# A change to a kernel

A Trainium2 kernel in raw Bass. Each change is traced through the code before it is run; then its result is given, and at the end why.

## The inputs

From the reference program:

~~~python
D_MODEL = 1024
BATCH = 1
SEQ = 1024
DEPTH = 2
RG_WIDTH = D_MODEL // 2
RG_BLOCKS = 8
RG_BLOCK = RG_WIDTH // RG_BLOCKS
CONV_WIDTH = 4
RG_C = 8.0
GLA_HEADS = 4
GLA_VDIM = D_MODEL // 2
GLA_KDIM = GLA_VDIM // 2
GLA_HK = GLA_KDIM // GLA_HEADS
GLA_HV = GLA_VDIM // GLA_HEADS
GLA_LOWRANK = 16
GLA_GATE_TAU = 16.0
GLA_CHUNK = 64
EVEN_IN = 2 * RG_WIDTH + 2 * GLA_KDIM + 2 * GLA_VDIM + GLA_LOWRANK
MIX_WIDTH = RG_WIDTH + GLA_VDIM
FOX_HEADS = 16
FOX_HD = D_MODEL // FOX_HEADS
FOX_BLOCK = 128
ODD_IN = 4 * D_MODEL + FOX_HEADS
D_FF = 4 * D_MODEL
N_EVEN = (DEPTH + 1) // 2
N_ODD = DEPTH // 2
ALPHA = (2 * DEPTH) ** 0.25
BETA = (8 * DEPTH) ** -0.25
LN_EPS = 1e-5
RMS_EPS = 1e-6
DEPTH_2 = 1
D_MIX = D_MODEL
D_A = D_MIX // 2
D_B = D_MIX - D_A
HEADS_A = 4
HEAD_DIM_A = D_A // HEADS_A
HEADS_B = 8
CHUNK = 128
CONV_B_WIDTH = 31
D_FF_2 = 2816
CONV_F_WIDTH = 3
D_IN = 2 * D_A + 2 * D_B
DEEPNORM_ALPHA = (2.0 * DEPTH_2) ** 0.25
_first_inputs = second_inputs
def setup_inputs(seed=0):
    out = dict(first_inputs(seed))
    for name, value in second_inputs(seed + 1).items():
        if name != "x":
            out[name + "_2"] = value
    return out
def setup_inputs(seed=0):
    import zlib
    import numpy as np
    out = dict(_drawn_inputs(seed))
    spreads = {}
    factors = {'ev_conv_b': 2.803,
     'ev_rg_ba': 44.453,
     'ev_rg_bx': 31.743,
     'ev_gla_w_up': 2.748,
     'ev_gla_b_up': 8.0,
     'ev_gla_norm_g': 6.141,
     'od_b_f': 32.28,
     'od_q_norm_g': 8.0,
     'od_k_norm_g': 8.0,
     'mlp_b1': 3.722,
     'mlp_b2': 2.675,
     'ln1_g_2': 2.69}
    for name, (base, spread) in spreads.items():
        noise = np.random.default_rng([zlib.crc32(name.encode()), seed]).standard_normal(out[name].shape)
        drawn = base * np.exp(spread * noise) if base else spread * noise
        out[name] = __import__('jax').numpy.asarray(drawn.astype(out[name].dtype))
    for name, factor in factors.items():
        out[name] = (out[name] * factor).astype(out[name].dtype)
    return out
~~~

## The kernel

This version passes the check below. Parts that the changes do not touch are left out, as marked.

~~~python
from contextlib import ExitStack, contextmanager
import numpy as np
import concourse.bass as bass
from concourse import mybir
F32 = mybir.dt.float32
F32R = mybir.dt.float32r
ALU = mybir.AluOpType
ACT = mybir.ActivationFunctionType
P = 128
D = 1024
SEQ = 1024
HALF = 512
# ... lines 13 to 27 left out
class Tally:
# ... lines 29 to 36 left out
    def wait_at(self, k):
        v = self.n + self.j + k
        if self.it is None:
            if v > 0:
                self.eng.wait_ge(self.sem, v)
        elif self.per == 0:
            if v > 0:
                self.eng.wait_ge(self.sem, v)
        else:
            assert v > 0, (self.sem, v)
            self.eng.wait_ge(self.sem, self.it * self.per + v)
# ... lines 48 to 84 left out
class Plan:
# ... lines 86 to 89 left out
        self.after = {}
        self.raw_last = {}
    def add(self, name, count, tiles, items, lead=0):
# ... lines 93 to 96 left out
        if items == 0:
            ph["first"] = []
            for j, (_, last, slot, _) in enumerate(tiles):
# ... lines 100 to 102 left out
                elif slot == 0:
# ... lines 104 to 120 left out
        for j, (_, last, slot, _) in enumerate(tiles):
# ... lines 122 to 163 left out
FF_DOWN = D_FF2 // P // 2
FF_SLOT = {"p1": (0, 0), "p2": (0, 1), "p6": (1, 0), "p5": (3, 0), "p7": (2, 0), "p3": (2, 1), "p4": (3, 1)}
FF_ORDER = ("p1", "p2", "p6", "p5", "p7", "p3", "p4")
FF_NTH = {name: i + 1 for i, name in enumerate(FF_ORDER)}
FF_RES = 16
FF_HALVES = [(j, h) for j in range(FF_DOWN - 2) for h in range(2)]
FF_HALVES += [(FF_DOWN - 2 + j, h) for h in range(2) for j in range(2)]
# ... lines 171 to 184 left out
BY_BLOCK = [[(4 * h + t, m) for t in range(4) for m in range(2)] for h in range(2)]
BY_COLUMN = [[(4 * h + t, m) for m in range(2) for t in range(4)] for h in range(2)]
OUT_UNITS = BY_BLOCK[0] + BY_BLOCK[1]
def odd_step(p, i):
# ... lines 189 to 191 left out
    elif i >= 5:
        units = [] if p == 6 else [("o", p, j) for j in (8 + 2 * (i - 5), 9 + 2 * (i - 5))]
    elif p == 0:
# ... lines 195 to 215 left out
for _i, _key in enumerate(OD_LAST):
    OD_BANK.append((0, 1, 5, 6, 7)[_i % 5] if _i < 10 else (0, 1, 5)[_i % 3])
    OD_USES.append(_key)
OD_AT = {key: i for i, key in enumerate(OD_USES)}
OD_FREED = {}
for _key in OD_USES:
    _sem = "od_wd" if _key[0] == "o" else "od_wa"
# ... lines 223 to 242 left out
SP_AT = {key: i for i, key in enumerate(SP_ITEMS)}
SP_A = {key: i for i, key in enumerate([k for k in SP_ITEMS if k[0] in "buv"])}
# ... lines 245 to 278 left out
EV_AT = {key: i for i, key in enumerate(EV_ITEMS)}
EV_A = {key: i for i, key in enumerate([k for k in EV_ITEMS if k[0] in ("x", "y", "ga", "gx", "z", "zu", "q", "k", "v", "g", "o")])}
T_AT = {key: i for i, key in enumerate(transposition_order())}
T_BANK, T_BEFORE = [], []
for _i, _key in enumerate(transposition_order()):
# ... lines 284 to 286 left out
    elif _key[:2] == ("d", 0):
        T_BANK.append(4 + _key[2] % 2)
    elif _key[:2] in (("c", 1), ("d", 1)):
# ... lines 290 to 293 left out
def build(nc, A, out):
    ctx = ExitStack()
    with ctx:
        base = 16512
        end = nc.sbuf_usable_end
        def at(name, shape, offset, dt=F32):
# ... lines 300 to 311 left out
        def small(name, shape, dt=F32):
# ... lines 313 to 346 left out
        def S(name):
            name = PAST[name][0] if name in PAST else name
            if name not in sems:
                sems[name] = ctx.enter_context(nc.semaphore(name))
            return sems[name]
# ... lines 352 to 383 left out
        def tile_t(w, k0, starts):
            w_ = 256 // len(starts)
            return lambda it, r: [(view3(r, 4)[:, :, i * w_:(i + 1) * w_],
                                   w.rearrange("(k p) m -> p k m", p=P)[:, k0:k0 + 4, bass.ds(s(it), w_)])
                                  for i, s in enumerate(starts)]
# ... lines 389 to 523 left out
        FSH = [at(f"FSH{i}", [P, 2, SEQ], a, F32R) for i, a in enumerate((f0 + 16 * KB, u0))]
        FSL = [at(f"FSL{i}", [P, 2, SEQ], a + 8 * KB, F32R) for i, a in enumerate((f0 + 16 * KB, u0))]
# ... lines 526 to 555 left out
        OO = [at(f"OO{i}", [P, HALF], a) for i, a in enumerate((e0 + 50 * KB, e0 + 52 * KB, e0 + 58 * KB, top + 6 * KB))]
# ... lines 557 to 564 left out
        HCH, HCL, WCH, WCL = ([at(f"{n}{r}", [P, HALF], ring_at[r] + 2 * KB * i, F32R) for r in range(4)]
                              for i, n in enumerate(("HCH", "HCL", "WCH", "WCL")))
# ... lines 567 to 601 left out
        VR, NMR = (at(n, [P, 16], s0 + 64640 + 64 * i) for i, n in enumerate(("VR", "NMR")))
        LBR, LBN = (at(n, [P, 4], s0 + 64768 + 32 * i) for i, n in enumerate(("LBR", "LBN")))
        BSX = [at(f"BSX{i}", [P, P], a) for i, a in enumerate((names["BLK"], names["MASKA"], names["IDENTR"], s0 + 64832))]
# ... lines 605 to 615 left out
        def _(pe):
# ... lines 617 to 631 left out
            def three(out, parts, signal=None):
                for i, (wh, wl, xh, xl) in enumerate(parts):
# ... lines 634 to 671 left out
            def out_item(b, tb, mh, parts, signal=None):
                o = PS[:, b * HALF:(b + 1) * HALF]
                x = slice((tb % 4) * P, (tb % 4 + 1) * P)
                for i, (wh, wl, xh, xl) in enumerate(parts):
# ... lines 676 to 679 left out
            def out_rows(rows, halves=(0, 1), between=None):
                for h in halves:
                    for i, (tb, mh) in enumerate(BY_BLOCK[h]):
# ... lines 683 to 687 left out
            def t_bank(key):
# ... lines 689 to 692 left out
                elif before is not None:
# ... lines 694 to 719 left out
            def ada_columns(sums, col, b=7):
                ada_sum.take()
                for i, s in enumerate(sums):
# ... lines 723 to 741 left out
            def seven_products(last_up):
# ... lines 743 to 774 left out
                with rounds(pe, ROUNDS_S - 1, (w1, 2), (a_free, 4), (d_free, 28), (wc, 7), (hc, 7)):
                    for i, (m, h) in enumerate(QUARTERS):
# ... lines 777 to 779 left out
            def mlp(l):
# ... lines 781 to 790 left out
                def down(quad, h, first, take=0):
                    banks = []
                    for q in range(2):
                        if first:
                            h_ready.take(2)
                        if take:
                            w_ready.take(take)
                        for j, (tb, mh) in enumerate(quad):
                            if q == 0:
                                banks.append(d_bank())
                            b = banks[j]
                            x = slice((tb % 4) * P, (tb % 4 + 1) * P)
                            t = tiles[4 + 2 * mh + q]
                            for k in range(2):
                                c = slice(k * HALF, (k + 1) * HALF)
                                i = 2 * q + k
                                last = i == 3
                                pe.matmul(bank(b), HH[:, i, x], t[0][:, c], start=(i == 0), stop=False)
                                pe.matmul(bank(b), HL[:, i, x], t[0][:, c], start=False, stop=False)
                                mm = pe.matmul(bank(b), HH[:, i, x], t[1][:, c], start=False, stop=last)
                            if last:
                                mm.then_inc(done, 1)
# ... lines 813 to 815 left out
                q0, q1 = BY_COLUMN[0][0:4], BY_COLUMN[0][4:8]
# ... lines 817 to 824 left out
                down(q0, 0, True, 1)
                t_u(n, 1, 4, 5)
                down(q1, 0, False, 1)
# ... lines 828 to 831 left out
                down(BY_COLUMN[1][0:4], 1, True)
                down(BY_COLUMN[1][4:8], 1, False)
                if l == 0:
                    pe.wait_ge(S("t_free"), T_AT["u", 1, 1, 7] + 1)
                    with rounds(pe, 6, (w_ready, 8), (a_free, 8), (d_free, 16), (h_ready, 8), (ada_sum, 2)) as it:
                        for h in range(2):
                            for i in range(4):
                                up(i, h)
                            for g in range(2):
                                down(BY_COLUMN[h][4 * g:4 * g + 4], h, g == 0, 1 - h)
# ... lines 842 to 846 left out
                    down(BY_BLOCK[0][0:4], 0, True)
                    down(BY_BLOCK[0][4:8], 0, False)
                    pe.wait_ge(S("mod_ready"), 5)
                else:
# ... lines 851 to 854 left out
                    down(BY_COLUMN[0][0:4], 0, True, 1)
                    down(BY_COLUMN[0][4:8], 0, False, 1)
# ... lines 857 to 864 left out
                down(BY_BLOCK[1][0:4], 1, True)
                t_u(n + 1, 0, 6, 7)
                down(BY_BLOCK[1][4:8], 1, False)
            h_ready = Tally(pe, S("h_ready"), 2)
            def even():
# ... lines 870 to 902 left out
                for c in range(4):
# ... lines 904 to 924 left out
                    elif c:
# ... lines 926 to 1037 left out
            def odd(fresh):
# ... lines 1039 to 1091 left out
                def scores(s, part):
# ... lines 1093 to 1098 left out
                    elif tb == 3 and p:
# ... lines 1100 to 1102 left out
                    for i, (a, b) in enumerate(((QH, KH), (QH, KL), (QL, KH))):
# ... lines 1104 to 1109 left out
                def turn_probs(s, h):
# ... lines 1111 to 1114 left out
                    for b in range(tb + 1):
# ... lines 1116 to 1121 left out
                        elif b == tb:
# ... lines 1123 to 1207 left out
            def spatial(fresh):
# ... lines 1209 to 1265 left out
                for c0 in (0, 2):
                    for h in range(2):
                        for c in (c0, c0 + 1):
                            for m in range(2):
# ... lines 1270 to 1275 left out
                                elif h == 0 and i == 1:
                                    t_rows(4, 2, 3)
                                    t_u(4, 1, 0, 1)
                                elif h == 0 and i == 2:
                                    t_u(4, 1, 2, 3)
                                elif h == 0 and i == 3:
# ... lines 1282 to 1327 left out
            def ffn(fresh):
# ... lines 1329 to 1350 left out
                def round_(r):
                    b = r % 2
                    if r >= 2:
                        pe.wait_ge(*past("fp_c", 4 * (r - 1)))
                    product(r, "p1", b, True)
                    if r:
                        pe.wait_ge(*past("fp_d", 3 * (r - 1) + 1))
                    product(r, "p2", 6, True)
                    pe.wait_ge(*past("fp_c", 4 * r + 1))
                    product(r, "p6", b, False)
                    if r:
                        pe.wait_ge(*past("fp_d", 3 * r))
                    product(r, "p5", 7, True)
                    pe.wait_ge(*past("fp_c", 4 * r + 2))
                    product(r, "p7", b, False)
                    pe.wait_ge(*past("fp_c", 4 * r + 3))
                    product(r, "p3", 7, False)
                    pe.wait_ge(*past("fp_d", 3 * r + 2))
                    product(r, "p4", b, False)
                def down(n0, j, h, order):
                    s = j % 2
                    for i, (tb, mh) in enumerate(order):
                        n = n0 + i
                        if n < 8:
                            name, count = FD_ENTRY[n]
                            pe.wait_ge(*past(name, count))
                        else:
                            pe.wait_ge(*past("fd_add", n - 7))
                        o = bank(FD_BANK[n % 8])
                        x = slice(tb * P, (tb + 1) * P)
                        wh, wl = WDH[s][mh], WDL[s][mh]
                        pe.wait_ge(*past("fd_w", 2 * j + 2 if h or order != BY_COLUMN[0] else 2 * j + mh + 1))
                        for k in range(2):
                            if i == 0:
                                pe.wait_ge(*past("fd_lo", 4 * j + 2 * h + k + 1))
                            c = slice(k * HALF, (k + 1) * HALF)
                            pe.matmul(o, FSH[s][:, k, x], wh[:, c], start=(k == 0), stop=False)
                            pe.matmul(o, FSL[s][:, k, x], wh[:, c], start=False, stop=False)
                            mm = pe.matmul(o, FSH[s][:, k, x], wl[:, c], start=False, stop=(k == 1))
                        mm.then_inc(S("fd_mm"), 1)
                up(0, 0, fresh)
                up(0, 1)
                t_u(5, 1, 0, 1)
                up(0, 2, None, {2: (2,), 5: (3,)})
                up(0, 3, None, {2: (4,), 5: (5,)})
                t_u(5, 1, 6, 7)
                for m in range(4):
                    up(1, m, fresh if m == 0 else None)
                assert turn["a"] % NA == 0
                a_free.wait_at(NA - 1)
                for r in range(FF_ROUNDS):
                    if r == 1:
# ... lines 1403 to 1409 stand in the diff
            mlp(1)
            spatial(4)
            ffn(5)
        @block.scalar
        def _(act):
            gd = Tally(act, S("gemm_done"))
            chain = Chain(act, S("act_chain"))
            mine = Tally(act, S("a_free"), NA)
            turn = [0]
            half = lambda h: slice(h * HALF, (h + 1) * HALF)
            col = lambda t, j: t[:, j:j + 1]
            def a_bank():
                gd.take()
                turn[0] += 1
                return bank((turn[0] - 1) % NA)
            def settle():
                act.sem_inc(S("turns"), 1)
            def free(ins):
                ins.then_inc(S("a_free"), 1)
                mine.skip()
            ada_step = Tally(act, S("ada_step"), 6 * NK)
            ada_row = lambda l, j, k, n: A["ada_w"][l, j].rearrange("(k p) m -> p k m", p=P)[:, k:k + n, :]
            def block_stds(h):
                act.wait_ge(S("nv"), nv_done[0] + 1)
                nv_done[0] += 1
                act.activation(RS[:, 4 * h:4 * h + 4], MV8[:, 4 * h:4 * h + 4, 1], ACT.Sqrt, bias=EPSL[:, :])\
                    .then_inc(S("ns"), 1)
            nv_done = [0]
            def squares(t, waste, sem, count):
                act.wait_ge(S(sem), count)
                chain.done(act.activation(waste, X[:, t, :], ACT.Square, bias=MV8[:, t, 0:1], scale=-1.0,
                                          accum_out=MV8[:, t, 1:2]))
            def root(out, squared):
                act.activation(out, squared, ACT.Sqrt, bias=EPSL[:, :], scale=1.0 / D).then_inc(S("ns"), 1)
            def share_norm(n):
                act.wait_ge(S("nmr"), SHARED_NORMS.index(n) + 1)
                for t in (2, 3):
                    act.activation(X[:, t, :], X[:, t, :], ACT.Identity, bias=NMX[:, t:t + 1],
                                   scale=RS[:, t:t + 1]).then_inc(S("xa"), 1)
            def t_take(key):
                act.wait_ge(S("t_done"), T_AT[key] + 1)
                return bank(T_BANK[T_AT[key]])
            def t_u(n, h, *ks):
                ug, ub = (MOD[:, 0, 8:16], MOD[:, 0, 0:8]) if n == 0 else norm_vec(n)
                for k in ks:
                    b = t_take(("u", n, h, k))
                    act.activation(UH[:, k, half(h)], b, ACT.Identity, bias=col(ub, k), scale=col(ug, k))
                    if n == 5 and (h == 0 or k < 4):
                        raw = RS1[:, k, :] if h else RS2[:, k, :] if k < 4 else RS4[:, k - 4, :]
                        act.activation(raw, b, ACT.Identity, bias=col(ub, k), scale=col(ug, k)).then_inc(S("t_free"), 1)
                        continue
                    act.activation(b, b, ACT.Identity, bias=col(ub, k), scale=col(ug, k)).then_inc(S("t_free"), 1)
# ... lines 1462 to 1815 left out
            def odd():
# ... lines 1817 to 1844 left out
                def v_out(key):
# ... lines 1846 to 1849 left out
                    elif n:
# ... lines 1851 to 1928 left out
                for s in range(64):
# ... lines 1930 to 1938 left out
                    elif i == 5 and p < 7:
                        round_qk("k", p + 1, 1)
                    elif i == 7 and p < 7:
                        load_nf(p + 1, 0)
                    elif i == 1 and p:
# ... lines 1944 to 1946 left out
                    elif i == 0 and p:
# ... lines 1948 to 1968 left out
            def spatial():
# ... lines 1970 to 1978 left out
                def u_gelu(c, h):
                    b = sp_bank(("u", c, h))
                    if h:
                        act.wait_ge(S("sm_ready"), c + 1)
                    free(act.activation(UU[:, c, :], b, ACT.Gelu, bias=pv("b_in_2", c)))
# ... lines 1984 to 2017 left out
                        ins.then_inc(S("lb_n"), 1)
                def silus(h, *cs):
                    for c in cs:
                        b = t_take(("d", h, c))
                        g, bb = pv("ln_b_g_2", c), pv("ln_b_b_2", c)
                        act.activation(UL[:, c, half(h)], b, ACT.Silu, bias=bb, scale=g)
                        act.activation(VS[:, c, :], b, ACT.Silu, bias=bb, scale=g)\
                            .then_inc(S("t_free"), 1)
                def round_mix(h):
                    for c in range(4):
                        act.wait_ge(S("sp_ty"), 4 * h + c + 1)
                        act.activation(UH[:, c, half(h)], UU[:, c, :], ACT.Copy).then_inc(S("smh"), 1)
                gates(0, 0)
                t_rows(4, 0, 1, 2, 3)
                t_u(4, 1, 0, 1)
                gates(1, 0)
                t_u(4, 1, 2, 3, 4, 5, 6, 7)
                act.activation(WST[:, :, :], t_take(("w", 0)).rearrange("p (h t) -> p h t", h=4), ACT.Copy)\
                    .then_inc(S("t_free"), 1)
                gates(0, 1)
                gates(1, 1)
                act.activation(TY[:, :, :], t_take(("s", 0)).rearrange("p (h t) -> p h t", h=4), ACT.Copy)\
                    .then_inc(S("t_free"), 1)
                gates(2, 0)
                gates(3, 0)
                gates(2, 1)
                gates(3, 1)
                u_gelu(0, 0)
                u_gelu(1, 0)
                conv_out(0, 0)
                u_gelu(2, 0)
                u_gelu(3, 0)
                act.wait_ge(S("x_ready"), res_pool(4))
                v_gelu(0, 0, 1, 2, 3)
                v_gelu(1, 0, 1)
                conv_out(2, 0)
                v_gelu(1, 2, 3)
                v_gelu(0, 4)
                conv_rows(0, 1)
                v_gelu(0, 5)
                conv_rows(2, 3)
                v_gelu(0, 6)
                v_std(0)
                v_gelu(0, 7)
                v_apply(0)
                v_gelu(1, 4)
                conv_std(0)
                v_gelu(1, 5)
                conv_apply(0)
                conv_out(0, 1)
                v_gelu(1, 6, 7)
                round_mix(0)
# ... lines 2070 to 2078 stand in the diff
                conv_out(2, 1)
                conv_std(1)
                conv_apply(1)
                silus(1, 0, 1, 2, 3)
                gd.skip(len(SP_ITEMS))
                for t in range(4):
                    squares(t, UU[:, 0:2, :].rearrange("p a b -> p (a b)"), "y0_mean", t + 1)
                root(RS[:, 0:4], MV8[:, 0:4, 1])
                share_norm(5)
                t_u(5, 0, *range(NK))
            def ffn():
                block_stds(1)
                item0 = PH["ffn"]["I"]
                taps = lambda n, c, r=0: PV[:, pcol[n] + 44 * r + c:pcol[n] + 44 * r + c + 1]
                def first_item(h, m):
                    act.wait_ge(S("gemm_done"), item0 + 4 * h + m + 1)
                    b = bank(turn[0] % NA)
                    turn[0] += 1
                    c = m if m < 2 else 20 + m
                    if h:
                        act.wait_ge(*past("f0_conv", 4))
                        if m >= 2:
                            act.wait_ge(*past("f0_f", 2))
                        else:
                            act.wait_ge(*past("f0_silu", m + 1))
                    act.activation(FZ[:, m, 2:2 + HALF], b, ACT.Copy)
                    ins = act.activation(bank(2 + m), b, ACT.Identity, bias=taps("conv_f_b_2", c),
                                         scale=taps("conv_f_w_2", c, 2))
                    free(ins)
                def first_silu(h, m):
                    act.wait_ge(*past("f0_conv", 4 * h + m + 1))
                    if h:
                        act.wait_ge(*past(f"f_sent{m}", 16))
                    act.activation(FO[m][:, :], bank(2 + m), ACT.Silu).then_inc(S("f0_silu"), 1)
                def s_hi(n, k):
                    sem, count = {3: ("s3_raw", k + 1), 2: ("s2_raw", k + 1), 4: ("s4_raw", k + 1), 1: ("s4_lo", k + 1)}[n]
                    act.wait_ge(*past(sem, count))
                    if n == 4:
                        act.wait_ge(S("gemm_done"), item0 + 8)
                    out = UH[:, k, HALF:SEQ] if n == 4 else {3: US3H, 2: US2H, 1: US1H}[n][:, k, :]
                    raw = {3: RS3, 2: RS2, 4: RS4, 1: RS1}[n][:, k, :]
                    act.activation(out, raw, ACT.Copy).then_inc(S(f"s{n}_hi"), 1)
                src = {"p1": RAW[0][:, 0:HALF], "p2": RAW[0][:, HALF:D], "p3": RAW[1][:, HALF:D], "p6": FT2[:, :],
                       "p5": FT1[:, :], "p7": FPR["p7"][:, :], "p4": FPR["p4"][:, :]}
                def w_hi(r, name):
                    if r == 0:
                        act.wait_ge(S("gemm_done"), item0 + 5 + FF_SLOT[name][0])
                    else:
                        act.wait_ge(*past("fp_mm", 7 * (r - 1) + FF_NTH[name]))
                    sem, count = {"p1": ("f_ra", 16 * (r + 1)), "p2": ("f_ra", 16 * (r + 1)), "p3": ("f_rb", 16 * (r + 1)),
                                  "p6": ("ft2", r + 1), "p5": ("ft1", r + 1), "p7": ("ft3", r + 1), "p4": ("ft4", r + 1)}[name]
                    act.wait_ge(*past(sem, count))
                    act.activation(FPH[name][:, :], src[name], ACT.Copy).then_inc(S("fp_hi"), 1)
                def copy(r, nth, out, b):
                    act.wait_ge(*past("fp_mm", 7 * r + nth))
                    act.activation(out, bank(b), ACT.Copy).then_inc(S("fp_c"), 1)
# ... lines 2135 to 2139 left out
                def last_gate(r):
                    if r:
                        act.wait_ge(*past("fp_cv", 4 * r))
                    copy(r, 7, z[1], r % 2)
# ... lines 2144 to 2149 left out
                    act.wait_ge(*past(f"f_sent{h}", 16 * (2 + r)))
                    act.activation(FO[h][:, :], bank(2 + h), ACT.Silu).then_inc(S("fp_s"), 1)
                def f_hi(j):
                    act.wait_ge(*past("f_raw", 16 * (j + 1)))
                    if j == 1:
                        act.wait_ge(*past("fp_mm", 7 * _R + 6))
                    elif j >= 2:
                        act.wait_ge(*past("fd_mm", 16 * (j - 1)))
                    else:
                        act.wait_ge(*past("fp_mm", 7 * _R + 4))
                    for h in range(2):
                        for k in range(2):
                            act.activation(FSH[j % 2][:, k, half(h)], FRAW[:, k, half(h)], ACT.Copy).then_inc(S("fd_hi"), 1)
                act.wait_ge(*past("fy_free", 1))
                first_item(0, 0)
                t_u(5, 1, 0, 1)
                first_item(0, 1)
                t_u(5, 1, 2, 3, 4, 5)
                first_item(0, 2)
                t_u(5, 1, 6, 7)
                first_item(0, 3)
                first_silu(0, 0)
                first_silu(0, 1)
                for k in range(4):
                    s_hi(3, k)
                first_item(1, 0)
                w_hi(0, "p1")
                w_hi(0, "p2")
                for k in range(4):
                    s_hi(2, k)
                first_item(1, 1)
                w_hi(0, "p6")
                first_item(1, 2)
                first_silu(1, 0)
                first_item(1, 3)
                w_hi(0, "p5")
                for k in range(4):
                    s_hi(4, k)
                first_silu(1, 1)
                s_hi(1, 0)
                act.wait_ge(*past("f0_conv", 8))
                copy(0, 1, z[0], 0)
                for k in range(1, 4):
                    s_hi(1, k)
                w_hi(0, "p7")
                w_hi(0, "p3")
                for r in range(FF_ROUNDS):
                    if r:
                        last_gate(r - 1)
                        act.wait_ge(*past("fp_cv", 4 * r - 3))
                        copy(r, 1, z[0], r % 2)
                    w_hi(r, "p4")
# ... lines 2202 to 2222 stand in the diff
                    act.wait_ge(*past("fp_d", 3 * r + 3))
                    if r:
                        act.wait_ge(*past("fp_f", 2 * r))
                    tap_2(r, 1, z[2], 4)
                    tap_2(r, 1, z[3], 5)
                f_hi(0)
                last_gate(_R)
                silu(_R, 1)
                for j in range(1, FF_DOWN):
                    f_hi(j)
                def end_normed(t):
                    act.wait_ge(S("end_r"), t + 1)
                    act.activation(X[:, t, :], X[:, t, :], ACT.Identity, bias=NMX[:, t:t + 1],
                                   scale=RS[:, t:t + 1]).then_inc(S("end_x"), 1)
                for t in range(NT):
                    squares(t, WASTE[:, :], "end_mean", t + 1)
                    root(RS[:, t:t + 1], MV8[:, t:t + 1, 1])
                    if 1 <= t <= END_POOL:
                        end_normed(t - 1)
            even()
            mlp(0)
            odd()
            mlp(1)
            spatial()
            ffn()
        @block.vector
        def _(dve):
            gd = Tally(dve, S("gemm_done"))
            ns = Tally(dve, S("ns"))
            af = Tally(dve, S("a_free"), NA)
            mine = Tally(dve, S("d_free"), ND)
            chain = Chain(dve, S("dve_chain"))
            ada_in, ada_step = [Tally(dve, S(f"ada_in{i}")) for i in range(3)], Tally(dve, S("ada_step"))
            turn = [0]
            half = lambda h: slice(h * HALF, (h + 1) * HALF)
            def d_bank():
                gd.take()
                turn[0] += 1
                return bank(NA + (turn[0] - 1) % ND)
            def free(ins):
                ins.then_inc(S("d_free"), 1)
                mine.skip()
            def ada_add(out, w, k, signal=None):
                c = CS[:, k:k + 1]
                if k == 0:
                    ins = dve.tensor_scalar(out, w, c, None, ALU.mult)
                else:
                    ins = dve.scalar_tensor_tensor(out=out, in0=w, scalar=c, in1=out, op0=ALU.mult, op1=ALU.add)
                ins.then_inc(S("ada_step"), 1)
                ada_step.take()
                if k == NK - 1:
                    dve.sem_inc(S("ada_sum"), 1)
            def add_x(order, between=None):
                for i, (tb, mh) in enumerate(order):
# ... lines 2277 to 2424 left out
            def even():
# ... lines 2426 to 2464 left out
                def rows(c, *halves):
                    for h in halves:
                        gd.wait_at(EV_AT["r", c, 8 * h])
                        ev_add("r", c, BY_BLOCK[h], 8 * h)
# ... lines 2469 to 2472 left out
                def ev_add(m, c, order, first=0, between=None):
                    for i, (tb, mh) in enumerate(order):
# ... lines 2475 to 2529 left out
                for p in range(2):
# ... lines 2531 to 2605 left out
                    def second_half(i):
# ... lines 2607 to 2609 left out
                        elif i == 2:
                            normed(2)
                        elif i == 3:
                            normed(3)
                        elif i == 4:
                            low_o(2)
                        elif i == 5:
# ... lines 2617 to 2619 left out
                    ev_add("R", p, BY_BLOCK[0], 0, second_half)
                    if p == 0:
                        ev_add("R", p, BY_BLOCK[1], 8)
# ... lines 2623 to 2625 left out
                ev_add("R", 1, BY_BLOCK[1][0:2], 8)
# ... lines 2627 to 2629 left out
                ev_add("R", 1, BY_BLOCK[1][2:8], 10, lambda i: blocks_with_rows.get(i + 2, lambda: None)())
# ... lines 2631 to 2649 left out
            def seven_products():
# ... lines 2651 to 2682 left out
                def regular(i):
# ... lines 2684 to 2686 left out
                    elif f is not None:
                        low(f)
                def final(i):
                    if SUMS_AT.get(i) not in (0, 1):
                        regular(i)
                    if i == 15:
                        merge(X21, X22)
# ... lines 2694 to 2701 left out
                products(final)
            def mlp(l):
# ... lines 2704 to 2725 left out
                add_x(BY_COLUMN[0][0:4])
                ul(n, 1, 4, 5)
                add_x(BY_COLUMN[0][4:8])
# ... lines 2729 to 2733 left out
                add_x(BY_COLUMN[1])
                if l == 0:
                    with rounds(dve, 6, (gd, 24), (mine, 16), (hh_ready, 8), (ada_in[0], 128), (ada_in[1], 128),
                                (ada_step, 16)):
                        for h in range(2):
# ... lines 2739 to 2742 left out
                            add_x(BY_COLUMN[h])
# ... lines 2744 to 2753 left out
                if l == 0:
                    for i in range(4):
                        low(i)
                    add_x(BY_BLOCK[0][0:4])
                    stats(0, 1)
                    add_x(BY_BLOCK[0][4:8])
                    stats(2, 3)
                else:
# ... lines 2762 to 2775 left out
                    add_x(BY_COLUMN[0][0:4])
# ... lines 2777 to 2779 left out
                    add_x(BY_COLUMN[0][4:8], between=lambda i: half_stats(i - 1, 1) if i else None)
# ... lines 2781 to 2794 left out
                add_x(BY_BLOCK[1][0:4])
                stats(4, 5)
                ul(n + 1, 0, 6, 7)
                add_x(BY_BLOCK[1][4:8])
                stats(6, 7)
                af.skip(64)
            def odd():
# ... lines 2802 to 2871 left out
                    dve.tensor_tensor(x, bank(OD_BANK[OD_AT[key]]), x, ALU.add).then_inc(S("od_wd"), 1)
# ... lines 2873 to 2904 left out
                for s in range(64):
# ... lines 2906 to 2916 left out
                    elif i == 0 and p:
# ... lines 2918 to 2925 left out
                    elif i == 1 and p:
# ... lines 2927 to 2930 left out
                    def between():
                        if i == 4:
                            out_lo(p, 1)
                        elif i == 0 and p:
# ... lines 2935 to 2959 left out
            def spatial():
# ... lines 2961 to 2970 left out
                def conv(c0, h, between):
                    mine.wait_at(0)
                    for i in range(2 * CONV_B):
# ... lines 2974 to 2977 left out
                        elif h:
                            dve.wait_ge(S("sp_cx"), c0 + i + 1)
                        elif c0 and i == 0:
# ... lines 2981 to 3014 left out
                def inverse(r, m, mean, sem, h):
                    dve.wait_ge(S(f"{sem}_std"), h + 1)
                    chain.done(dve.reciprocal(r, r))
                    dve.scalar_tensor_tensor(out=m, in0=mean, scalar=-1.0, in1=r, op0=ALU.mult, op1=ALU.mult)\
                        .then_inc(S(f"{sem}_r"), 1)
                def v_inverse(h):
                    inverse(VR[:, :], NMR[:, :], MV[:, :, 0], "va", h)
                def conv_inverse(h):
                    inverse(LBR[:, :], LBN[:, :], MVB[:, :, 0], "lb", h)
# ... lines 3024 to 3114 left out
            def ffn():
# ... lines 3116 to 3134 left out
                def first_f(h, m):
                    dve.wait_ge(*past("f0_silu", 2 * h + m + 1))
                    dve.wait_ge(*past("f0_conv", 4 * h + m + 3))
                    dve.tensor_tensor(FO[m][:, :], bank(4 + m), FO[m][:, :], ALU.mult).then_inc(S("f0_f"), 1)
# ... lines 3139 to 3171 left out
                def t4(r):
                    if r == 0:
                        dve.wait_ge(S("gemm_done"), PH["ffn"]["I"] + 8)
                    else:
                        dve.wait_ge(*past("fp_mm", 7 * (r - 1) + 7))
                    dve.wait_ge(*past("ft2", r + 1))
                    dve.tensor_tensor(FPR["p4"][:, :], b21, FT2[:, :], ALU.subtract).then_inc(S("ft4"), 1)
# ... lines 3179 to 3212 left out
                                      FSH[j % 2][:, k, half(h)].bitcast(F32), ALU.subtract).then_inc(S("fd_lo"), 1)
                fd_start = past("fd_add", 0)[1]
                added_to = Tally(dve, S("fd_add"), fd_start)
                def fd_bank():
                    n = added_to.n - fd_start
                    dve.wait_ge(*past("fd_mm", n + 1))
                    return bank(FD_BANK[n % 8])
                def fd_free(ins):
                    ins.then_inc(S("fd_add"), 1)
                    added_to.skip()
                def inverse(t):
                    ns.take()
                    r = RS[:, t:t + 1]
                    chain.done(dve.reciprocal(r, r))
                    if t < END_POOL:
                        dve.scalar_tensor_tensor(out=NMX[:, t:t + 1], in0=MV8[:, t:t + 1, 0], scalar=-1.0, in1=r,
                                                 op0=ALU.mult, op1=ALU.mult).then_inc(S("end_r"), 1)
                def end_mean(t, behind):
                    added_to.wait_at(-behind)
                    dve.tensor_scalar(MV8[:, t, 0:1], BST8[:, t, 0:1], BST8[:, t, 1:2], 1.0 / D, ALU.add, ALU.mult)\
                        .then_inc(S("end_mean"), 1)
                def end_add(tb, mh):
                    fd_free(added(tb, mh, fd_bank()))
                def plain_add(tb, mh):
                    x = X[:, tb, half(mh)]
                    fd_free(dve.tensor_tensor(x, fd_bank(), x, ALU.add))
                def final(t):
                    x = X[:, t, :]
                    chain.done(dve.scalar_tensor_tensor(out=x, in0=x, scalar=MV8[:, t, 0:1], in1=XG[6][:, :],
                                                        op0=ALU.subtract, op1=ALU.mult))
                    dve.scalar_tensor_tensor(out=x, in0=x, scalar=RS[:, t:t + 1], in1=XB[6][:, :],
                                             op0=ALU.mult, op1=ALU.add).then_inc(S("y_ready"), 1)
                xhat(5, 1)
                first_conv(0, 0)
                ul(5, 1, 0, 1)
                first_conv(0, 1)
                ul(5, 1, 2, 3, 4, 5)
                first_conv(0, 2)
                ul(5, 1, 6, 7)
                first_conv(0, 3)
                for k in range(4):
                    s2_raw(k)
                first_f(0, 0)
                first_f(0, 1)
                for k in range(4):
                    s4_raw(k)
                first_conv(1, 0)
                first_conv(1, 1)
                t1_t2(0)
                first_conv(1, 2)
                first_f(1, 0)
# ... lines 3264 to 3274 stand in the diff
                    if r:
                        t4(r)
                        conv(r - 1, 0, 1, 4, 4)
                    sum_(r, 2, 0, 0, 6, 1)
                    dve.wait_ge(*past("fp_d", 3 * r + 1))
                    fch.done(dve.tensor_copy(GG[:, 1, 0:2], GG[:, 0, HALF:HALF + 2]))
                    if r:
                        gated(r - 1, 1)
                    conv(r, 0, 0, 1, 1)
                    if r + 1 < FF_ROUNDS:
                        t1_t2(r + 1)
                    if 2 <= r < 2 + FF_RES // 2:
                        residual(2 * r - 4)
                        residual(2 * r - 3)
                    sum_(r, 5, 1, 1, r % 2, 3)
                    if r + 1 < FF_ROUNDS:
                        t3(r + 1)
                    sum_(r, 6, 1, 0, 7, 2)
                    if r == _R:
                        f_lo(0, 0, 0)
                        f_lo(0, 0, 1)
                    conv(r, 1, 0, 2, 2)
                    conv(r, 1, 1, 3, 3)
                    gated(r, 0)
                f_lo(0, 1, 0)
                f_lo(0, 1, 1)
                conv(_R, 0, 1, 4, 4)
                gated(_R, 1)
                dve.wait_ge(*past("x5", FF_RES))
                for j, h in FF_HALVES[:-3]:
                    for i, (tb, mh) in enumerate(BY_COLUMN[h]):
# ... lines 3306 to 3322 stand in the diff
                        end_mean(i // 2 + 3, 1)
                    if i == 4:
                        inverse(4)
                        final(4)
                end_mean(7, 0)
                for t in range(5, NT):
                    inverse(t)
                    final(t)
            even()
            mlp(0)
            odd()
            mlp(1)
            spatial()
            ffn()
        @block.sync
        def _(sp):
            xin = A["x"].rearrange("a (t p) d -> p (a t) d", p=P)
            ada = A["ada_w"][0, 0].rearrange("(k p) m -> p k m", p=P)
            def first_columns(g):
                for k in range(NK):
                    src = ada[:, k, 0:2 * D].rearrange("p (a b c) -> p a b c", a=2, b=2)[:, :, g, :]
                    sp.dma_start(ADS[g][k // 4][:, k % 4, :].rearrange("p (a c) -> p a c", a=2), src)\
                        .then_inc(S(f"ada0_in{g}{ada_tile(k)[0]}"), 16)
            def ffn_loads():
                sent = [0, 0]
                def raw_b(r):
                    if r == 0:
                        sp.wait_ge(S("w_ready"), PH["ffn"]["W"] + 4)
                    else:
                        sp.wait_ge(*past("fp_lo", 7 * (r - 1) + 6))
                    sp.dma_start(view3(RAW[1], NK), cols(w_up, (r + FF_PLAIN) * P + D_FF2)).then_inc(S("f_rb"), 16)
                def raw_a(r):
                    if r == 0:
                        sp.wait_ge(S("w_ready"), PH["ffn"]["W"] + 3)
                    else:
                        sp.wait_ge(*past("fp_lo", 7 * (r - 1) + 2))
                        sp.wait_ge(*past("ft4", r))
                    sp.dma_start(view3(RAW[0], NK), cols(w_up, (r + FF_PLAIN) * P)).then_inc(S("f_ra"), 16)
                def send(i, n, h, sem, count):
                    sp.wait_ge(*past(sem, count))
                    sp.dma_start(ffd[n * P:(n + 1) * P, h * HALF:(h + 1) * HALF], FO[i][:, :]).then_inc(S(f"f_sent{i}"), 16)
                    sent[i] += 16
                def residual_rows(q):
                    if q:
                        sp.wait_ge(*past("x5", 4 * q))
                    for dst, name in ((LG, "ln1_g_2"), (LB, "ln1_b_2")):
                        sp.dma_start(dst[:, :], A[name][q * 256:(q + 1) * 256].unsqueeze(0).broadcast_to([P, 256]))\
                            .then_inc(S("row5_in"), 16)
                def gated_rows(j):
                    if j == 0:
                        sp.wait_ge(*past("fp_mm", 7 * _R + 2))
# ... lines 3374 to 3410 left out
                for j in range(2, FF_DOWN):
                    if j == FF_DOWN - 1:
# ... lines 3413 to 3421 left out
            small_loads += [(QKG[64 * e:64 * e + 64, i:i + 1], A[n].rearrange("a h -> h a"))
                            for i, n in enumerate(("od_q_norm_g", "od_k_norm_g")) for e in range(2)]
# ... lines 3424 to 3426 left out
            for ph in plan.order:
# ... lines 3428 to 3437 left out
                def load(it, *js):
                    for j, (src, _, _, _) in enumerate(ph["tiles"]):
# ... lines 3440 to 3453 left out
                        elif v > 0:
# ... lines 3455 to 3488 left out
                elif ph["count"] > 1:
# ... lines 3490 to 3494 left out
            for dst, name in ((XG[6], "ln2_g_2"), (XB[6], "ln2_b_2")):
                sp.dma_start(dst[:, :], A[name].unsqueeze(0).broadcast_to([P, D])).then_inc(S("row6_in"), 16)
            orow = out.rearrange("a (t p) d -> (a t) p d", p=P)
            for i, t in enumerate(END_ORDER):
# ... lines 3499 to 3505 left out
        def _(pool):
# ... lines 3507 to 3619 left out
            def ffn_weights():
# ... lines 3621 to 3672 left out
                for j in range(FF_DOWN):
                    for t in range(2):
                        down_tile(j, t)
            for ph in plan.order:
                T = len(ph["tiles"])
                def split(it, after=0, js=range(99)):
                    for j, (src, _, slot, gate) in enumerate(ph["tiles"]):
# ... lines 3680 to 3687 left out
                        if ph["items"]:
# ... lines 3689 to 3697 left out
                            elif v > 0:
# ... lines 3699 to 3726 left out
                if ph["count"] > 1:
                    per = [16 * sum(len(t[0](0, RAW[0])) for j, t in enumerate(ph["tiles"]) if j % NRAW == i)
# ... lines 3729 to 3735 left out
            pool.wait_ge(S("row6_in"), 32)
# ... lines 3737 to 3759 left out
    shape, dtype = _OUTS[0]
# ... lines 3761 to 3764 left out
~~~

## The check

Each version is built for the chip and then run in the instruction-level simulator with its race detector on. The run must end, and the outputs must be finite and agree with the reference within bounds. A version can fail by a data race, a semaphore race, a deadlock, NaN or inf, wrong values, a read of memory that it has not written, or a refusal by the build. The simulator fills memory that was never written with NaN and refuses most reads of bytes that still belong to an earlier tile. The race detector takes semaphore waits and drains, with what follows from them, as order. Queue order serves between TensorE's matmuls and transposes, except in the row-tile case below; on another engine it does not order a compute instruction's write after an earlier compute instruction's read, whatever the distance. It also counts as data races, when nothing orders them, two engines on one PSUM bank and 32-partition quadrant, reads included; two matmuls from different row tiles of one tiling mode into one bank and quadrant; and two Pool instructions in which different Q7 cores both read or both write the same 16 partitions, the cores being counted from each operand's start partition. A wait on an engine's compute instruction covers its earlier compute instructions. Most reads of SBUF or PSUM bytes last written under another tensor's name are refused, padding included.

## Change 1, to the kernel above

~~~diff
--- before.py
+++ after.py
@@ -1403,7 +1403,7 @@
                         a_free.wait_at(NA)
                     round_(r)
                 for q, (j, h) in enumerate(FF_HALVES):
-                    down(8 * q, j, h, BY_BLOCK[1] if q == len(FF_HALVES) - 1 else BY_COLUMN[h])
+                    down(8 * q, j, h, (BY_BLOCK if j == FF_DOWN - 1 else BY_COLUMN)[h])
             even()
             mlp(0)
             odd(2)
@@ -2070,9 +2070,9 @@
                 silus(0, 0, 1)
                 v_std(1)
                 u_gelu(0, 1)
+                u_gelu(1, 1)
                 v_apply(1)
                 silus(0, 2, 3)
-                u_gelu(1, 1)
                 u_gelu(2, 1)
                 u_gelu(3, 1)
                 round_mix(1)
@@ -2202,21 +2202,23 @@
                     if r:
                         silu(r - 1, 1)
                     nxt = r + 1 < FF_ROUNDS
+                    if r == 0:
+                        copy(r, 3, z[2], 0)
                     act.wait_ge(*past("fp_d", 3 * r + 1))
                     if r == 0:
                         act.wait_ge(*past("f0_f", 4))
                     else:
                         act.wait_ge(*past("fp_s", 2 * r - 1))
                     tap_2(r, 0, z[0], 2)
-                    copy(r, 3, z[2], r % 2)
+                    if r:
+                        copy(r, 3, z[2], r % 2)
                     if nxt:
                         w_hi(r + 1, "p1")
                         w_hi(r + 1, "p2")
                     silu(r, 0)
+                    copy(r, 4, z[3], 7)
                     if nxt:
                         w_hi(r + 1, "p6")
-                    copy(r, 4, z[3], 7)
-                    if nxt:
                         w_hi(r + 1, "p5")
                         w_hi(r + 1, "p7")
                         w_hi(r + 1, "p3")
@@ -3264,11 +3266,11 @@
                 first_conv(1, 3)
                 for k in range(4):
                     s4_lo(k)
-                t4(0)
                 t3(0)
-                first_f(1, 1)
                 for k in range(4):
                     s1_lo(k)
+                t4(0)
+                first_f(1, 1)
                 chain.done(dve.memset(GG[:, 0, 0:2], 0.0))
                 chain.done(dve.memset(GV[:, 0:2], 0.0))
                 for r in range(FF_ROUNDS):
@@ -3306,17 +3308,20 @@
                         plain_add(tb, mh)
                         if (h or j == FF_DOWN - 2) and i % 2:
                             f_lo(j + 1, i // 4, i // 2 % 2)
-                for i, (tb, mh) in enumerate(BY_COLUMN[0]):
+                for i, (tb, mh) in enumerate(BY_BLOCK[0]):
                     end_add(tb, mh)
-                    if i >= 5:
-                        end_mean(i - 5, 1)
+                    if i in (2, 4, 6):
+                        end_mean(i // 2 - 1, 1)
+                    elif i in (5, 7):
+                        inverse((i - 5) // 2)
                 end_mean(3, 0)
                 for i, (tb, mh) in enumerate(BY_COLUMN[1]):
                     plain_add(tb, mh)
-                    if i in (0, 1, 3, 5):
-                        inverse((i + 1) // 2)
-                dve.wait_ge(S("row6_in"), 32)
-                final(3)
+                    if i in (0, 2):
+                        inverse(i // 2 + 2)
+                    if i == 3:
+                        dve.wait_ge(S("row6_in"), 32)
+                        final(3)
                 for i, (tb, mh) in enumerate(BY_BLOCK[1]):
                     end_add(tb, mh)
                     if i in (2, 4, 6):
~~~

### Trace

1. Hunks in order.
   - PE `down` calls: (10,0) goes from `BY_COLUMN[0]` to `BY_BLOCK[0]`; FD banks, `fd_mm`, `fd_w`, `fd_lo`.
   - ACT spatial: `u_gelu(1, 1)` moves before `v_apply(1)`; `UU`, `sm_ready`, `a_free`.
   - ACT ffn: for r=0 `copy(r, 3, z[2], 0)` precedes the `fp_d`/`f0_f` waits; `copy(r, 4, z[3], 7)` precedes `w_hi(r + 1, "p6")`; bank 0, bank 7, `fp_c`.
   - DVE ffn: `t4(0)` and `first_f(1, 1)` move after `s1_lo`; `FPR["p4"]`, `FO[1]`, `ft4`, `f0_f`.
   - DVE tail: (10,0) adds go to `BY_BLOCK[0]`; `end_mean`, `inverse`, the `row6_in` wait and `final(3)` move; `X`, `MV8`, `RS`, `fd_add`, `ns`.

2. Halves and orders. FF_DOWN = 2816/128/2 = 11. `FF_HALVES` has 22 entries; q=18..21 are (9,0), (10,0), (9,1), (10,1). PE now uses BY_BLOCK for q=19 and q=21. DVE uses BY_BLOCK[0] for q=19, BY_COLUMN[1] for q=20 and BY_BLOCK[1] for q=21. The product order matches the consumer order, so each bank n%8 meets the right X tile.

3. Are both weight halves present for BY_BLOCK at q=19? The condition `h or order != BY_COLUMN[0]` is now true, so `fd_w` is awaited at 2*10+2 = 22 instead of 21 then 22. Both `WDH[0]` and `WDH[1]` of the slot are covered.

4. Spatial: does `a_free` order change? Between `u_gelu(0, 1)` and the old place stood `v_apply(1)` and `silus(0, 2, 3)`; `silus` increments `t_free` and no printed line shows `v_apply` using a bank. `u_gelu` still waits `sm_ready` ≥ 2 before overwriting `UU[:, 1]`. The PE emission order between u(1,1) and the transpositions is left out, so a cycle cannot be tested there.

5. ACT ffn: may z[2] be written before `f0_f` 4? The earlier `act.wait_ge(*past("f0_conv", 8))` already precedes `copy(0, 1, z[0], 0)`, so all first convolutions are over. The `f0_f` wait still precedes `tap_2(r, 0, z[0], 2)`. The definition of z is left out. Copies remain in the order 1, 3, 4, 7, so the `fp_c` counts 4r+1 to 4r+3 that PE awaits keep their meaning.

6. Can the earlier copies block? `copy(0, 3)` needs `fp_mm` 3, i.e. p1, p2, p6; p6 waits `fp_c` 1, given by `copy(0, 1)`. `copy(r, 4)` needs p5, which needs `fp_d` 3r for r>0, from the previous round. Neither needs the instructions now placed later.

7. DVE `t4(0)` later: is `RAW[0]` or `FT2` overwritten first? `raw_a(1)` waits `ft4` 1 explicitly. `t1_t2(1)`, which refills FT2, follows the load counted in `f_ra`, as far as its name and its raw input tell; its body is left out. `w_hi(0, "p4")` waits `ft4` 1 on ACT, after `s_hi(1, k)`, so `s1_lo` can finish first. No cycle appears.

8. DVE tail, means. At i=2 of q=19 three adds are issued; `end_mean(0, 1)` waits for all but one, so (0,0) and (0,1) are done. i=4 and i=6 give blocks 1 and 2; `end_mean(3, 0)` waits for all eight. `inverse(0)` at i=5 follows `end_mean(1)`; ACT's `root` 0 needs only `end_mean` 1. `inverse(1)` at i=7 needs root 1, after `end_mean` 2. `end_normed(0)` needs `end_r` 1, given at i=5. This does not deadlock.

9. `final(3)` at i=3 of q=20: `inverse(3)` at i=2 took the fourth `ns`, which covers ACT's square of block 3; `chain.done` covers RS; `row6_in` is awaited. Where the row6 loads wait is partly left out.

10. X accumulation: what orders two DVE adds to one X tile? `plain_add` and `end_add` read and write `X[:, tb, half(mh)]`. Add n waits `fd_mm` n+1; matmul n waited `fd_add` n-7, so adds up to n-8 are complete. When two successive halves use the same order, a tile recurs at exactly distance 8 and is covered.

11. q=18 to q=19. (0,1) is i=4 in BY_COLUMN[0], add 8*18+4 = 148. In BY_BLOCK[0] it is i=1, add 153. Matmul 153 waits `fd_add` 146, which covers adds 0 to 145. Add 148 is outside.

12. Does another wait close it? PE at q=19, i=0 waits `fd_lo` up to 42. That is `f_lo(10, 0, 1)`, issued after i=3 of q=18, so it covers adds up to 147, one short. `f_lo(10, 1, *)` at i=5 and 7 is awaited by PE only for (10,1). The first `end_mean` wait comes at i=2, after add 153. `inverse(0)` comes at i=5. The bodies of `f_lo` and `added` are left out; no printed line waits on add 148.

13. q=20 to q=21, same question. (4,1) is add 164, then add 169; matmul 169 covers up to 161. Formerly `final(3)` stood between the two loops with its `chain.done`, covering all eight adds of q=20. Now `final(3)` runs at i=3 and covers up to add 163. The next `end_mean` follows i=2 of q=21. Add 164 is again uncovered: the move took away the separating wait.

14. Does queue order suffice? The Trainium skill's VectorE page says the drain does not make a same-engine read-after-write safe and reports stale reads for neighbouring instructions. The check does not let the DVE queue order a write after an earlier read at any distance: add 153 writes the tile add 148 reads. Tile (1,1) at i=3 is safe, since `end_mean(0, 1)` covers adds to 153.

15. Weighing. The means, inverses, `final(3)` and the moved copies close on the printed lines. The in-place X adds at distance 5 have no printed order, first at tile (0,1) in q=19, then (4,1) in q=21. The numbers would likely be right; the forecast is a data race on X between two VectorE adds. The reservation is a wait hidden in `f_lo` or `added`.

Verdict before the run: it fails with a data race (chance of passing: 30 in 100).

### Result

The version failed with a data race.

~~~text
RaceCondition: Single-core race (core 0)
READ(X_49) without proper synchronization with prior op WRITE(X_49) which is DVE instruction #3622, but this READ is only synchronized with DVE instructions through #3621.
Prior Instruction I-26756 : DVE TensorTensor wait:S[od_s0]>=245 out=[dt.float32@X_49_set+512:[[8192, 128], [1, 512]]] in=[dt.float32@PS_set+1024:[[4096, 128], [1, 512]], dt.float32@X_49_set+512:[[8192, 128], [1, 512]]] op=AluOpType.add  update:S[od_wd]++1
Current Instruction I-26770 : DVE TENSOR_TENSOR_REDUCE_ADD_ADD wait:S[od_s0]>=250 out=[dt.float32@X_49_set+512:[[8192, 128], [1, 512]], dt.float32@BST8_71_set+1:[[96, 128], [1, 1]]] in=[dt.float32@PS_set:[[4096, 128], [1, 512]], dt.float32@X_49_set+512:[[8192, 128], [1, 512]], 0, 1] isa_opcode=174 verify=True op_name=TENSOR_TENSOR_REDUCE_ADD_ADD rd1_en=True subdim=0 shape=CustomDveShape.TTSS imm2=0.0 row=2 perf_max=0 stateful=False 
~~~

## Trying a fix

Steps 11 and 12 found it: #3622 is add 148, the plain write of X_49+512 (wait 245), #3621 is add 147, and the reducing reader (wait 250) is add 153. Step 13 gives the twin, 164 to 169. Both second adds need a count four behind.

~~~diff
--- before.py
+++ after.py
@@ -3310,4 +3310,6 @@
                             f_lo(j + 1, i // 4, i // 2 % 2)
                 for i, (tb, mh) in enumerate(BY_BLOCK[0]):
+                    if i == 1:
+                        added_to.wait_at(-4)
                     end_add(tb, mh)
                     if i in (2, 4, 6):
@@ -3324,4 +3326,6 @@
                         final(3)
                 for i, (tb, mh) in enumerate(BY_BLOCK[1]):
+                    if i == 1:
+                        added_to.wait_at(-4)
                     end_add(tb, mh)
                     if i in (2, 4, 6):
~~~

At i=1, 153 and 169 adds are issued, so the waits ask for 149 and 165 beyond the start and cover adds 148 and 164. Only issued adds are counted, so neither wait can deadlock. The end_mean at i=2 covers later tiles. What remains is the tail not yet run: the row6_in wait now stands mid-loop, and its load's gate is left out. Chance of passing: 85 in 100.

The patched version passed the check.

The run confirms that the two waits, as real order, cure the fault; the patched version was not run on a chip. They leave every order that the change set as it is. The second hunk was not tested alone. "#3621 is add 147" is likely false: the loop issues `f_lo(j + 1, i // 4, i // 2 % 2)` between adds 147 and 148, so #3621 is likely `f_lo(10, 0, 1)`.

## Why change 1 failed

The rule comes from the message: a read needs synchronization with the prior write. Before the change, `BY_COLUMN[0]` in both loops kept each tile at distance 8, which matmul's `fd_add` wait covers.

The Trainium skill's VectorE page measured that one intervening DVE operation removes the stale read. Adds 149 to 152 intervene, so likely only the checker objects; no chip run shows it.

The trace in hindsight. The forecast of the trace was right. Steps 11 and 12 decided it and hold.

Step 14 set a write-after-read rule beside read-after-write; the message reports the latter. Steps 4, 5, 7, 8, 9 and 13 lean on left-out bodies or orders, step 13 on `Chain`.

The result settles step 15's reservation: no hidden wait in `f_lo` or `added` covers the pair. Step 13's second fault, (4,1) at adds 164 and 169, was not run without a wait; the patched version waits there too.

To carry over. When one of two successive in-place accumulation loops changes its tile order, recompute each tile's recurrence distance against the depth that the bank-recycling wait covers, and check whether a moved instruction carried the wait that separated the loops.
